# Rescheduling the RMS-scale steps across the first gate/up projections of both SwiGLU blocks

A Trainium2 kernel in Tile, reviewed for correctness before it was run.

## The reference

~~~python
import math
import jax, jax.numpy as jnp
from jax import lax
import numpy as np
D_MODEL = 1024
BATCH = 1
SEQ = 1024
DEPTH = 1
D_FF = 2816
FFN_RES = 0.5
GLA_HEADS = 4
GLA_DK = 128
GLA_DV = 256
GLA_RANK = 16
GLA_TAU = 16.0
DN_HEADS = 8
DN_DK = 128
DN_DV = 128
CONV_K = 4
CHUNK = 64
EPS = 1e-6
GLA_QK = GLA_HEADS * GLA_DK
GLA_V = GLA_HEADS * GLA_DV
DN_QK = DN_HEADS * DN_DK
DN_V = DN_HEADS * DN_DV
IN_SIZES = (GLA_QK, GLA_QK, GLA_V, GLA_V, GLA_RANK,
            DN_QK, DN_QK, DN_V, DN_V, DN_HEADS, DN_HEADS,
            D_MODEL, D_MODEL)
D_IN = sum(IN_SIZES)
kernel_name = "macaron_gla_gdn_gated_merge"
def rms_norm(x, w):
    xf = x.astype(jnp.float32)
    xf = xf * lax.rsqrt(jnp.mean(xf * xf, axis=-1, keepdims=True) + EPS)
    return xf.astype(x.dtype) * w
def head_rms_norm(o, w, heads):
    b, t, _ = o.shape
    oh = o.reshape(b, t, heads, -1)
    oh = oh * lax.rsqrt(jnp.mean(oh * oh, axis=-1, keepdims=True) + EPS) * w.astype(jnp.float32)
    return oh.reshape(b, t, -1)
def swiglu(h, w_gate, w_up, w_down):
    return (jax.nn.silu(h @ w_gate) * (h @ w_up)) @ w_down
def to_chunks(t, heads):
    b, T, _ = t.shape
    return t.reshape(b, T // CHUNK, CHUNK, heads, -1).transpose(0, 3, 1, 2, 4)
def scalar_chunks(t):
    b, T, h = t.shape
    return t.reshape(b, T // CHUNK, CHUNK, h).transpose(0, 3, 1, 2)
def from_chunks(t):
    b, h, n, c, d = t.shape
    return t.transpose(0, 2, 3, 1, 4).reshape(b, n * c, h * d)
def causal_depthwise_conv(x, w):
    c = x.shape[-1]
    return lax.conv_general_dilated(
        x, w[:, None, :], window_strides=(1,), padding=[(CONV_K - 1, 0)],
        dimension_numbers=("NWC", "WIO", "NWC"), feature_group_count=c)
def gla_attention(q, k, v, log_a):
    f32 = jnp.float32
    q = to_chunks(q.astype(f32), GLA_HEADS) * GLA_DK ** -0.5
    k = to_chunks(k.astype(f32), GLA_HEADS)
    v = to_chunks(v.astype(f32), GLA_HEADS)
    b = jnp.cumsum(to_chunks(log_a.astype(f32), GLA_HEADS), axis=3)
    b_last = b[:, :, :, -1:, :]
    causal = jnp.tril(jnp.ones((CHUNK, CHUNK), bool))
    q_in = q * jnp.exp(b)
    scores = jnp.einsum("bhnid,bhnjd->bhnij", q_in, k * jnp.exp(-b))
    scores = jnp.where(causal, scores, 0.0)
    o_intra = jnp.einsum("bhnij,bhnjv->bhniv", scores, v)
    k_state = k * jnp.exp(b_last - b)
    a_chunk = jnp.exp(b_last[:, :, :, 0, :])
    def step(S, xs):
        qc, kc, vc, ac = xs
        o = jnp.einsum("bhcd,bhdv->bhcv", qc, S)
        S = S * ac[..., None] + jnp.einsum("bhcd,bhcv->bhdv", kc, vc)
        return S, o
    bsz = q.shape[0]
    S0 = jnp.zeros((bsz, GLA_HEADS, GLA_DK, GLA_DV), f32)
    xs = (jnp.moveaxis(q_in, 2, 0), jnp.moveaxis(k_state, 2, 0),
          jnp.moveaxis(v, 2, 0), jnp.moveaxis(a_chunk, 2, 0))
    _, o_inter = lax.scan(step, S0, xs)
    return from_chunks(o_intra + jnp.moveaxis(o_inter, 0, 2))
def gated_delta_attention(q, k, v, g, beta):
    f32 = jnp.float32
    q = to_chunks(q.astype(f32), DN_HEADS)
    k = to_chunks(k.astype(f32), DN_HEADS)
    q = q * lax.rsqrt(jnp.sum(q * q, -1, keepdims=True) + EPS) * DN_DK ** -0.5
    k = k * lax.rsqrt(jnp.sum(k * k, -1, keepdims=True) + EPS)
    v = to_chunks(v.astype(f32), DN_HEADS)
    G = jnp.cumsum(scalar_chunks(g.astype(f32)), axis=-1)
    beta = scalar_chunks(beta.astype(f32))[..., None]
    causal = jnp.tril(jnp.ones((CHUNK, CHUNK), bool))
    strict = jnp.tril(jnp.ones((CHUNK, CHUNK), bool), k=-1)
    decay = jnp.exp(jnp.where(causal, G[..., :, None] - G[..., None, :], -jnp.inf))
    k_beta = k * beta
    kk = jnp.einsum("bhnid,bhnjd->bhnij", k_beta, k) * decay
    M = jnp.eye(CHUNK, dtype=f32) + jnp.where(strict, kk, 0.0)
    rhs = jnp.concatenate([v * beta, k_beta * jnp.exp(G)[..., None]], axis=-1)
    sol = lax.linalg.triangular_solve(M, rhs, left_side=True, lower=True, unit_diagonal=True)
    u, w = sol[..., :DN_DV], sol[..., DN_DV:]
    qk = jnp.einsum("bhnid,bhnjd->bhnij", q, k) * decay
    q_dec = q * jnp.exp(G)[..., None]
    G_last = G[..., -1:]
    k_state = k * jnp.exp(G_last - G)[..., None]
    g_chunk = jnp.exp(G_last[..., 0])
    def step(S, xs):
        qdc, qkc, uc, wc, kc, gc = xs
        v_new = uc - jnp.einsum("bhcd,bhdv->bhcv", wc, S)
        o = jnp.einsum("bhcd,bhdv->bhcv", qdc, S) + jnp.einsum("bhij,bhjv->bhiv", qkc, v_new)
        S = S * gc[..., None, None] + jnp.einsum("bhcd,bhcv->bhdv", kc, v_new)
        return S, o
    bsz = q.shape[0]
    S0 = jnp.zeros((bsz, DN_HEADS, DN_DK, DN_DV), f32)
    xs = tuple(jnp.moveaxis(t, 2, 0) for t in (q_dec, qk, u, w, k_state, g_chunk))
    _, o = lax.scan(step, S0, xs)
    return from_chunks(jnp.moveaxis(o, 0, 2))
def hybrid_mixer(h, w_in, w_gla_gate, b_gla_gate, conv_w, dn_a_log, dn_dt_bias,
                 gla_head_norm, dn_head_norm, w_out):
    proj = h @ w_in
    cuts = [int(c) for c in np.cumsum(IN_SIZES)[:-1]]
    (gq, gk, gv, gr, glr, dq, dk, dv, dgate, dbeta, da, merge_a, merge_b) = jnp.split(proj, cuts, axis=-1)
    log_a = jax.nn.log_sigmoid(glr @ w_gla_gate + b_gla_gate).astype(jnp.float32) / GLA_TAU
    o_a = gla_attention(gq, gk, gv, log_a)
    o_a = head_rms_norm(o_a, gla_head_norm, GLA_HEADS) * jax.nn.silu(gr)
    qkv = jax.nn.silu(causal_depthwise_conv(jnp.concatenate([dq, dk, dv], axis=-1), conv_w))
    dq, dk, dv = qkv[..., :DN_QK], qkv[..., DN_QK:2 * DN_QK], qkv[..., 2 * DN_QK:]
    g = -jnp.exp(dn_a_log.astype(jnp.float32)) * jax.nn.softplus((da + dn_dt_bias).astype(jnp.float32))
    beta = jax.nn.sigmoid(dbeta)
    o_b = gated_delta_attention(dq, dk, dv, g, beta)
    o_b = head_rms_norm(o_b, dn_head_norm, DN_HEADS) * jax.nn.silu(dgate)
    y = jax.nn.sigmoid(merge_a) * o_a + jax.nn.sigmoid(merge_b) * o_b
    return y.astype(h.dtype) @ w_out
def setup_inputs(seed: int = 0) -> dict:
    key = jax.random.key(seed)
    ks = jax.random.split(key, 24)
    L = DEPTH
    f32 = jnp.float32
    def dense(k, fan_in, shape):
        return jax.random.normal(k, shape, f32) * fan_in ** -0.5
    def gain(k, shape):
        return 1.0 + 0.02 * jax.random.normal(k, shape, f32)
    dt = jnp.exp(jax.random.uniform(ks[11], (L, DN_HEADS), f32, math.log(1e-3), math.log(1e-1)))
    return {
        "x": jax.random.normal(ks[0], (BATCH, SEQ, D_MODEL), f32),
        "ffn1_norm": gain(ks[1], (L, D_MODEL)),
        "ffn1_w_gate": dense(ks[2], D_MODEL, (L, D_MODEL, D_FF)),
        "ffn1_w_up": dense(ks[3], D_MODEL, (L, D_MODEL, D_FF)),
        "ffn1_w_down": dense(ks[4], D_FF, (L, D_FF, D_MODEL)),
        "mix_norm": gain(ks[5], (L, D_MODEL)),
        "w_in": dense(ks[6], D_MODEL, (L, D_MODEL, D_IN)),
        "w_gla_gate": dense(ks[7], GLA_RANK, (L, GLA_RANK, GLA_QK)),
        "b_gla_gate": 0.1 * jax.random.normal(ks[8], (L, GLA_QK), f32),
        "conv_w": dense(ks[9], CONV_K, (L, CONV_K, 2 * DN_QK + DN_V)),
        "dn_a_log": jnp.log(jax.random.uniform(ks[10], (L, DN_HEADS), f32, 1.0, 16.0)),
        "dn_dt_bias": dt + jnp.log(-jnp.expm1(-dt)),
        "gla_head_norm": gain(ks[12], (L, GLA_DV)),
        "dn_head_norm": gain(ks[13], (L, DN_DV)),
        "w_out": dense(ks[14], D_MODEL, (L, D_MODEL, D_MODEL)),
        "ffn2_norm": gain(ks[15], (L, D_MODEL)),
        "ffn2_w_gate": dense(ks[16], D_MODEL, (L, D_MODEL, D_FF)),
        "ffn2_w_up": dense(ks[17], D_MODEL, (L, D_MODEL, D_FF)),
        "ffn2_w_down": dense(ks[18], D_FF, (L, D_FF, D_MODEL)),
        "final_norm": gain(ks[19], (D_MODEL,)),
    }
def reference(x, ffn1_norm, ffn1_w_gate, ffn1_w_up, ffn1_w_down, mix_norm, w_in,
              w_gla_gate, b_gla_gate, conv_w, dn_a_log, dn_dt_bias, gla_head_norm,
              dn_head_norm, w_out, ffn2_norm, ffn2_w_gate, ffn2_w_up, ffn2_w_down,
              final_norm):
    h = x
    for layer in range(DEPTH):
        h = h + FFN_RES * swiglu(rms_norm(h, ffn1_norm[layer]), ffn1_w_gate[layer],
                                 ffn1_w_up[layer], ffn1_w_down[layer])
        h = h + hybrid_mixer(rms_norm(h, mix_norm[layer]), w_in[layer], w_gla_gate[layer],
                             b_gla_gate[layer], conv_w[layer], dn_a_log[layer], dn_dt_bias[layer],
                             gla_head_norm[layer], dn_head_norm[layer], w_out[layer])
        h = h + FFN_RES * swiglu(rms_norm(h, ffn2_norm[layer]), ffn2_w_gate[layer],
                                 ffn2_w_up[layer], ffn2_w_down[layer])
    return rms_norm(h, final_norm)
_drawn_inputs = setup_inputs
def setup_inputs(seed=0):
    import zlib
    import numpy as np
    out = dict(_drawn_inputs(seed))
    spreads = {}
    factors = {'ffn1_norm': 5.222,
     'mix_norm': 3.413,
     'b_gla_gate': 4.49,
     'gla_head_norm': 31.164,
     'dn_head_norm': 28.932,
     'ffn2_norm': 21.067,
     'final_norm': 8.042}
    for name, (base, spread) in spreads.items():
        noise = np.random.default_rng([zlib.crc32(name.encode()), seed]).standard_normal(out[name].shape)
        drawn = base * np.exp(spread * noise) if base else spread * noise
        out[name] = __import__('jax').numpy.asarray(drawn.astype(out[name].dtype))
    for name, factor in factors.items():
        out[name] = (out[name] * factor).astype(out[name].dtype)
    return out
~~~

## The kernel before

This version passed the check below.

Parts that the change does not touch are left out, as marked.

~~~python
from contextlib import ExitStack, nullcontext
import concourse.bass as bass
import concourse.tile as tile
from concourse import mybir
from concourse._compat import with_exitstack
F32 = mybir.dt.float32
F32R = mybir.dt.float32r
I32 = mybir.dt.int32
AF = mybir.ActivationFunctionType
ALU = mybir.AluOpType
PSUM = bass.MemoryType.PSUM
DRAM = bass.MemoryType.DRAM
P = 128
T = 1024
D = 1024
FF = 2816
KT = D // P
NF = FF // P
EPS = 1e-6
NEG = -1e30
NCH = T // P
QSQ = (EPS * P) ** 0.5
D0 = [18, 19]
DCH = [[20, 16, 21, 17], [0, 2, 1, 3], [4, 6, 5, 7], [8, 10, 9, 11]]
DTAIL = [12, 13, 14, 15]
HALVES = ((0, 512), (512, 512))
LO, HI = slice(0, 512), slice(512, 1024)
FIRST = ((0, 256), (256, 256), (512, 512))
LAST = ((0, 512), (512, 256), (768, 256))
OBLOCKS = [[0, 1, 2, 3], [4, 5, 6, 7]]
C_ID, C_ONE, C_TRI, C_MIN, C_N = 0, 128, 256, 384, 512
P_F1, P_MX, P_F2, P_FN, P_GN, P_DN, P_BG, P_CW, P_AL, P_DT, P_N = (
    0, 8, 16, 24, 32, 34, 35, 39, 135, 136, 137)
ORDER = (0, 2, 4, 6, 1, 3, 5, 7)
PLAIN = (0, 1, 3, 5, 7)
GATES = ((), (), (), (), (), (), (4, 5), (6, 7))
SMALL = 0
U_DK, U_DQ, U_DV, U_GK, U_GQ, U_GV, U_GR, U_MA, U_DG, U_MB = (
    1, 9, 17, 25, 29, 33, 41, 49, 57, 65)
N_UNITS = 73
# ... lines 41 to 58 left out
):
    nc = tc.nc
    const = ctx.enter_context(tc.tile_pool(name="const", bufs=1))
    dram = ctx.enter_context(tc.tile_pool(name="dram", bufs=1, space=DRAM))
    xn = ctx.enter_context(tc.tile_pool(name="xn", bufs=1))
    wp = ctx.enter_context(tc.tile_pool(name="wp", bufs=4))
    rp = ctx.enter_context(tc.tile_pool(name="rp", bufs=2, side="right"))
    nc.scalar.preload_act_table_set("sqrt_and_others")
    cs = const.tile([P, C_TRI], F32, name="cs")
    prw = const.tile([P, 160], F32, name="pr")
# ... lines 69 to 76 left out
    ones = cs[:, C_ONE:C_ONE + P]
    stp = ctx.enter_context(ExitStack())
    banks = {}
    def divide(**bufs):
        stp.close()
        banks.update(bufs, pool=stp.enter_context(
            tc.tile_pool(name="pp", bufs=1, space=PSUM, reuse_waits="tile")))
    def psum(tag, n):
        return banks["pool"].tile([P, n], F32, name=tag, tag=tag, bufs=banks[tag])
    def ptile():
        return psum("ps", T)
    def bank():
        return psum("q", 512)
    divide(ps=2, q=4)
    def load_unit(src, keep=None, stage=None):
        res = []
        for hf in range(2):
            raw = stage() if stage else rp.tile([P, 512], F32, name="raw", tag="raw", bufs=2)
            nc.sync.dma_start(out=raw, in_=src[:, hf * 512:hf * 512 + 512])
            if keep is None:
                wh = wp.tile([P, 512], F32R, name="wh", tag="wh")
                wl = wp.tile([P, 512], F32R, name="wl", tag="wl")
            else:
                wh, wl = keep[:, 0, hf], keep[:, 1, hf]
            with tc.high_priority(offset=400):
                nc.scalar.copy(out=wh, in_=raw)
                nc.vector.tensor_sub(out=wl, in0=raw, in1=wh.bitcast(F32))
            res += [(wh[:, k * P:(k + 1) * P], wl[:, k * P:(k + 1) * P]) for k in range(4)]
        return res
    def split(src, hi, lo, eng=None):
        a = nc.scalar.copy(out=hi, in_=src)
        b = (eng or nc.vector).tensor_sub(out=lo, in0=src, in1=hi.bitcast(F32))
        return a.ins, b.ins
    def dense(ps, wcols, xs, m=P, segs=None, at=None, steps=None):
        n = len(wcols)
        groups = [[g] for g in segs] if segs else [HALVES]
        for group in groups:
            for i in range(n):
                (wh, wl), (xh, xl) = wcols[i], xs[i]
                for a, (w, x) in enumerate(((wh, xl), (wl, xh), (wh, xh))):
                    for s0, sn in group:
                        sl = slice(s0, s0 + sn)
                        mm = nc.tensor.matmul(out=ps[:m, sl], lhsT=w[:, :m], rhs=x[:, sl],
                                              start=(i == 0 and a == 0), stop=(i == n - 1 and a == 2))
                if at is not None and i in at:
                    advance(steps, mm.ins)
    def advance(steps, ins):
        try:
            steps.send(ins)
        except StopIteration:
            pass
    def dense_pair(items, xs, segs, pre=None, steps=None, ats=((4,), (2,)), when=0):
        for i, g in enumerate(segs):
            if pre:
                steps = pre(g) or steps
            for (ps, w, m), at in zip(items, ats):
                dense(ps, w, xs, m, (g,), at if steps and i == when else None, steps)
    def rsqrt_newton(pool, v, n, tag, bufs=None):
        y = pool.tile([P, n], F32, name=tag, tag=tag, bufs=bufs)
        t = pool.tile([P, n], F32, name=tag + "q", tag=tag + "q", bufs=bufs)
        nc.vector.tensor_scalar(out=t.bitcast(I32), in0=v.bitcast(I32), scalar1=1, scalar2=None,
                                op0=ALU.arith_shift_right)
        nc.vector.tensor_scalar(out=y.bitcast(I32), in0=t.bitcast(I32), scalar1=-1, scalar2=0x5f3759df,
                                op0=ALU.mult, op1=ALU.add)
        for _ in range(3):
            nc.vector.tensor_mul(out=t, in0=y, in1=y)
            nc.vector.scalar_tensor_tensor(out=t, in0=v, scalar=-0.5, in1=t, op0=ALU.mult, op1=ALU.mult)
            nc.vector.scalar_tensor_tensor(out=y, in0=t, scalar=1.5, in1=y, op0=ALU.add, op1=ALU.mult)
        return y
    def pinned(ins):
        return tc.issue_after(ins) if ins else nullcontext()
    def run(steps):
        while True:
            try:
                next(steps)
            except StopIteration as e:
                return e.value
    def rms_steps(h, seg, tp):
        s0, sn = seg
        sl, nb = slice(s0, s0 + sn), sn // P
        accs = []
        for k in range(KT):
            sq = tp("acc" if k < 2 else "sq")
            if k in (0,1):
                nc.gpsimd.tensor_mul(out=sq[:, :sn], in0=h[k][:, sl], in1=h[k][:, sl])
            else:
                nc.scalar.activation(out=sq[:, :sn], in_=h[k][:, sl], func=AF.Square)
            if k < 2:
                accs.append(sq)
            else:
                eng = nc.gpsimd if k in (4,) else nc.vector
                eng.tensor_add(out=accs[k % 2][:, :sn], in0=accs[k % 2][:, :sn], in1=sq[:, :sn])
        pin = yield
        vp = bank()
        with pinned(pin):
            for c in range(nb):
                for i in range(2):
                    nc.tensor.matmul(out=vp[:, c:c + 1], lhsT=accs[i][:, c * P:(c + 1) * P], rhs=ones[:, :1],
                                     start=(i == 0), stop=(i == 1))
        v, y, t = (tp(n)[:, :nb] for n in ("nv", "ny", "nt"))
        nc.scalar.activation(out=t, in_=vp[:, :nb], func=AF.Sqrt, scale=1.0 / D, bias=epsb)
        nc.vector.tensor_scalar(out=v, in0=vp[:, :nb], scalar1=1.0 / D, scalar2=EPS, op0=ALU.mult, op1=ALU.add)
        nc.vector.reciprocal(out=y, in_=t)
        nc.vector.tensor_mul(out=t, in0=y, in1=y)
        nc.vector.scalar_tensor_tensor(out=t, in0=t, scalar=-0.5, in1=v, op0=ALU.mult, op1=ALU.mult)
        nc.vector.scalar_tensor_tensor(out=y, in0=t, scalar=1.5, in1=y, op0=ALU.add, op1=ALU.mult)
        pin = yield
# ... lines 184 to 190 left out
    def norm_steps(h, seg, wcol, res, tp, y=None):
        s0, sn = seg
        sl = slice(s0, s0 + sn)
        if y is None:
            y = yield from rms_steps(h, seg, tp)
        for k in range(KT):
            if s0 == 0:
                res.append(new_x(k))
            n = tp("nx")[:, :sn]
            nc.vector.scalar_tensor_tensor(out=n, in0=h[k][:, sl], scalar=pr[:, wcol + k:wcol + k + 1], in1=y,
                                           op0=ALU.mult, op1=ALU.mult)
            norm_end[:] = split(n, res[k][0][:, sl], res[k][1][:, sl], nc.gpsimd if k % 2 else nc.vector)[1:]
    def scale_split(h, k, seg, wcol, res):
        sl = slice(seg[0], seg[0] + seg[1])
        if seg[0] == 0:
            res.append(new_x(k))
        hi, lo = (t[:, sl] for t in res[k])
        w = pr[:, wcol + k:wcol + k + 1]
# ... lines 209 to 226 left out
    def new_x(k):
        return (xn.tile([P, T], F32R, name=f"xh{k}", tag=f"xh{k}"),
                xn.tile([P, T], F32R, name=f"xl{k}", tag=f"xl{k}"))
    def block_units(blocks):
        base, units = 0, []
        for b in blocks:
            nd = 8 // len(b)
            units.append([(base + i, i * nd, nd) for i in range(KT // nd)])
            base += KT // nd
        return units
    def accumulate(wd, units, acts, h, scale, seg=None, step=None, held=None):
        nb = len(acts)
        for i, (ui, d0, nd) in enumerate(units):
            w = held[i] if held else load_unit(wd[ui])
            for dd in range(nd):
                cols = [w[j * nd + dd] for j in range(nb)]
                hd = h[d0 + dd]
                ps = ptile()
                dense(ps, cols, acts, segs=seg and (seg,))
                sl = slice(seg[0], seg[0] + seg[1]) if seg else slice(0, T)
                with tc.high_priority(offset=600 if seg else 0):
# ... lines 248 to 251 left out
    def hold(wd, units, tp):
        return [load_unit(wd[ui], tp.tile([P, 2, 2, 512], F32R, name=n, tag=n))
                for (ui, _, _), n in zip(units, ("t3h", "t3l", "t4h", "t4l"))]
    def s_tile(tp):
        return tp.tile([P, T], F32, name="s", tag="s", bufs=2)
    def norm_space(tp):
        w = [t[:, i * 512:i * 512 + 512] for t in (s_tile(tp), s_tile(tp)) for i in range(2)]
        for n, b in (("sr", 2), ("wt", 2), ("c11", 1), ("c21", 1), ("c22", 1)):
            w += [tp.tile([P, 512], F32, name=n, tag=n, bufs=b) for _ in range(b)]
        slots = {"acc": w[:4], "sq": w[4:8], "nx": w[8:]}
        nv, ny = ([tp.tile([P, 8], F32, name=n, tag=n, bufs=2) for _ in range(2)] for n in ("nv", "ny"))
        slots.update(nv=[t[:, :4] for t in nv], nt=[t[:, 4:] for t in nv], ny=[t[:, :4] for t in ny])
        used = {}
        def get(name):
            i = used.get(name, 0)
            used[name] = i + 1
            return slots[name][i % len(slots[name])]
        return get
    recent = []
    def strassen_products(tp, xs, tmp, corner, raws, place=bank, pool_steps=3, tq=None):
        comb = {}
        def tile512(n):
            return tp.tile([P, 512], F32, name=n, tag=n)
        def sums_own():
            for c in ("t2", "t3", "t4"):
                comb[c] = [(tq or tp).tile([P, 4, 512], F32R, name=c + p, tag=c + p) for p in "hl"]
            for k in range(4):
                def join(out, r, sl, eng):
                    eng.tensor_add(out=out, in0=xs[r][0][:, sl].bitcast(F32), in1=xs[r][1][:, sl].bitcast(F32))
                    return out
                b12 = join(corner(), k, HI, nc.vector)
# ... lines 283 to 291 left out
        def sums_inplace(k, tile):
            eng = nc.gpsimd if k < pool_steps else nc.vector
            hi, lo = xs[k][0][:, HI], xs[k][1][:, HI]
            v = tile(eng)
            eng.tensor_add(out=v, in0=lo.bitcast(F32), in1=hi.bitcast(F32))
            for t in xs[k]:
                eng.tensor_sub(out=v, in0=v, in1=t[:, LO].bitcast(F32))
            split(v, hi, lo, eng)
        def strassen(u0, u1, out, mid=None, early=False, begin=(None, None), last_sb=False):
# ... lines 301 to 308 left out
            def product(ps, w, xpart, first=False):
                wh = wp.tile([P, 512], F32R, name="wh", tag="wh")
                wl = wp.tile([P, 512], F32R, name="wl", tag="wl")
                with tc.high_priority(offset=400):
                    recent[:] = split(w, wh, wl)
                for k in range(4):
                    c = slice(k * P, k * P + P)
                    xh, xl = xpart(k)
                    for a, (p, q) in enumerate(((wh, xl), (wl, xh), (wh, xh))):
                        nc.tensor.matmul(out=ps, lhsT=p[:, c], rhs=q, start=(first and k == 0 and a == 0),
                                         stop=(k == 3 and a == 2), skip_group_check=not first)
            def keep(name, ps):
                t = tile512(name)
                with tc.high_priority(offset=400):
                    marks[0] = nc.scalar.copy(out=t, in_=ps).ins
                return t
            def add(t, ps):
                with tc.high_priority(offset=400):
                    marks[1] = nc.vector.tensor_add(out=t, in0=t, in1=ps).ins
                return t
            def part(r, sl):
                return lambda k: [t[:, sl] for t in xs[r + k]]
            def own(c):
                return lambda k: [t[:, k] for t in comb[c]]
            marks = [None, None]
            y = place()
            product(y, a11, part(0, LO), True)
            if begin[0]:
                begin[0]()
            c11 = keep("c11", y)
            q = place()
            product(q, a12, part(4, LO), True)
            if begin[1]:
                begin[1]()
            add(c11, q)
            out(0, LO, c11, q)
            s1 = combine(tmp(), a21, a22, ALU.add)
            combine(a21, a11, a21, ALU.subtract)
            combine(a11, s1, a11, ALU.subtract)
            combine(a12, a12, a11, ALU.subtract)
            if mid and early:
                mid(marks)
            product(y, a11, own("t2"))
            c21 = keep("c21", y)
            z = place()
            product(z, a21, own("t3"), True)
            c22 = keep("c22", z)
            if mid and not early:
                mid(marks)
            product(y, s1, part(0, HI))
            out(1, HI, add(c22, y), c22)
            product(z, a22, own("t4"))
            out(1, LO, add(c21, z), c21)
            product(y, a12, part(4, HI))
            if last_sb:
                out(0, HI, keep("c11", y), None)
            else:
                out(0, HI, y, tile512("c11"))
        return sums_own, sums_inplace, strassen
    def ffn(h, xs, wg, wu, wd, tq, tp, ysc, first, last, pre, steps, after):
        def act_tiles():
            return [tq.tile([P, T], F32R, name=n, tag=n, bufs=2) for n in ("ah", "al")]
        def gate_up(j):
            gps, ups = ptile(), ptile()
            if j == 0:
                dense_pair(((gps, load_unit(wg[j]), P), (ups, load_unit(wu[j], stage=stage), P)), xs, first, pre, steps,
                           ((4,), (1, 5)), len(first) - 1)
            else:
                dense(gps, load_unit(wg[j]), xs)
                dense(ups, load_unit(wu[j]), xs)
            a = s_tile(tp)
            if j == 0:
                b = tq.tile([P, T], F32, name="al", tag="al", bufs=2)
                with tc.high_priority(offset=400):
                    nc.scalar.copy(out=a, in_=gps)
                    nc.scalar.copy(out=b, in_=ups)
                gps, ups = a, b
            nc.vector.tensor_mul(out=a, in0=ysc, in1=gps)
            nc.scalar.activation(out=a, in_=a, func=AF.Silu)
            nc.vector.tensor_mul(out=a, in0=a, in1=ysc)
            done[:] = [nc.vector.tensor_mul(out=a, in0=a, in1=ups).ins]
            nc.sync.dma_start(out=a_d[j], in_=a)
        done = []
        a_d = dram.tile([NF, P, T], F32, name="a_d")
        def stage():
            return tp.tile([P, 512], F32, name="sr", tag="sr", bufs=2)
        def raws():
            return ([rp.tile([P, 512], F32, name="raw", tag="raw", bufs=2) for _ in range(2)] +
                    [stage() for _ in range(2)])
        def weight_sum():
            return tp.tile([P, 512], F32, name="wt", tag="wt", bufs=2)
        sums_own, sums_inplace, strassen = strassen_products(tp, xs, weight_sum, weight_sum, raws, pool_steps=2, tq=tq)
        def gate_up2(j):
            ss = [s_tile(tp), s_tile(tp)]
            def put_gate(i, sl, c, _):
                s, y = ss[i][:, sl], ysc[:, sl]
                with tc.high_priority(offset=400):
                    nc.vector.tensor_mul(out=s, in0=y, in1=c)
                    nc.scalar.activation(out=s, in_=s, func=AF.Silu)
                    nc.gpsimd.tensor_mul(out=s, in0=s, in1=y)
            strassen(wg[j], wg[j + 1], put_gate)
            hs = []
            def put_up(i, sl, c, _):
                s = ss[i][:, sl]
                with tc.high_priority(offset=400):
                    nc.vector.tensor_mul(out=s, in0=s, in1=c)
                    if j == D0[0]:
                        if not hs:
                            hs.extend(zip(act_tiles(), act_tiles()))
                        split(s, hs[0][i][:, sl], hs[1][i][:, sl])
            strassen(wu[j], wu[j + 1], put_up)
            if j < D0[0]:
                for i in (1, 0):
                    nc.sync.dma_start(out=a_d[j + i], in_=ss[i])
            return list(zip(*hs)) if hs else ss
        def part_steps(k, ss, ops):
            (b11, b12), (b21, b22) = ([t[:, LO], t[:, HI]] for t in ss)
            def keep(n, b):
                split(b, *(o[k] for o in ops[n]))
            def at(n):
                pins = ()
                for _ in range(n):
                    pins = yield
                stack = ExitStack()
                for p in pins or ():
                    stack.enter_context(tc.issue_after(p))
                return stack
            with (yield from at(2)):
                keep("b22", b22)
                nc.gpsimd.tensor_sub(out=b22, in0=b22, in1=b12)
                nc.gpsimd.tensor_sub(out=b12, in0=b12, in1=b11)
            with (yield from at(2)):
                keep("b11", b11)
                keep("b21", b21)
            with (yield from at(1)):
                keep("t3", b22)
                nc.gpsimd.tensor_add(out=b11, in0=b22, in1=b11)
            with (yield from at(1)):
                keep("t1", b12)
                nc.gpsimd.tensor_sub(out=b21, in0=b21, in1=b11)
            with (yield from at(1)):
                keep("t2", b11)
            with (yield from at(1)):
                keep("t4", b21)
        def chunk_ops(c):
            names = ("b11", "b21", "t2", "t3", "t1", "t4", "b22")
            res = {}
            for i, n in enumerate(names):
                if c % 2:
                    res[n] = [[t[:, k] for k in range(2)] for t in
                              (xn.tile([P, 2, 512], F32R, name=f"x{p}{i}", tag=f"x{p}{i}") for p in "hl")]
                elif i < 6:
                    m = ("t2h", "t2l", "t3h", "t3l", "t4h", "t4l")[i]
                    t = tq.tile([P, 4, 512], F32R, name=m, tag=m)
                    res[n] = [[t[:, 2 * p + k] for k in range(2)] for p in range(2)]
                else:
                    res[n] = [[tp.tile([P, 512], F32R, name=m, tag=m, bufs=bf) for m, bf in q]
                              for q in ((("c11", 1), ("c21", 1)), (("c22", 1), ("wt", 2)))]
            return res
        def prepare(c, ops, first=None):
            parts = [first] if first else []
            for k in range(len(parts), 2):
                ss = [p.tile([P, T], F32, name=n, tag=n, bufs=2)
                      for p, n in (((tq, "ah"), (tq, "al")) if k and c else ((tp, "s"), (tp, "s")))]
                for i in range(2):
                    nc.sync.dma_start(out=ss[i], in_=a_d[DCH[c][2 * i + k]])
                parts.append(ss)
            for k in range(2):
                yield from part_steps(k, parts[k], ops)
        def down(u, ops, h0, h1, steps):
            r1 = rp.tile([P, 512], F32, name="raw", tag="raw", bufs=2)
            r2 = tp.tile([P, 512], F32, name="sr", tag="sr", bufs=2)
            for i, t in enumerate((r1, r2)):
                nc.sync.dma_start(out=t, in_=u[:, i * 512:i * 512 + 512])
            w = tp.tile([P, 512], F32, name="wt", tag="wt", bufs=2)
            A, B = slice(0, 256), slice(256, 512)
            def load(t, n=512):
                wh = wp.tile([P, 512], F32R, name="wh", tag="wh")
                wl = wp.tile([P, 512], F32R, name="wl", tag="wl")
# ... lines 488 to 491 left out
                return wh, wl
            def product(ps, w, half, op, first=False):
                for k in range(2):
                    c = slice(half * 256 + k * P, half * 256 + k * P + P)
                    oh, ol = op[0][k], op[1][k]
                    for a, (p, q) in enumerate(((w[0], ol), (w[1], oh), (w[0], oh))):
                        nc.tensor.matmul(out=ps, lhsT=p[:, c], rhs=q, start=(first and k == 0 and a == 0),
                                         stop=(k == 1 and a == 2), skip_group_check=not first)
            def put(hd, sl, ps):
                with tc.high_priority(offset=400):
# ... lines 502 to 533 left out
        with tc.issue_after(done[0]):
            at = [tq.tile([P, T], F32, name="ah", tag="ah", bufs=2) for _ in range(2)]
            for i in range(4):
                sums_inplace(i, lambda eng: at[i % 2][:, (LO, HI)[i // 2]])
        for j in range(2, NF - 4, 2):
            gate_up2(j)
# ... lines 540 to 545 left out
        run(prep)
        for c in range(len(DCH)):
            prep = None
            if c + 1 < len(DCH):
                nops = chunk_ops(c + 1)
                prep = prepare(c + 1, nops)
# ... lines 552 to 559 left out
        for n in ("t2h", "t2l"):
            t = tq.tile([P, 4, 512], F32R, name=n, tag=n).rearrange("p (j a) t -> p j (a t)", j=2)
            kept.append([t[:, k] for k in range(2)])
        for i, j in enumerate(DTAIL):
            t = s_tile(tp)
            nc.sync.dma_start(out=t, in_=a_d[j])
            acts.append([x[i] for x in kept] if i < 2 else act_tiles())
            split(t, *acts[-1])
        tail = [(2 + 4 * len(DCH) + i, 2 * i, 2) for i in range(4)]
        prev = (tail, acts)
        sqrt_table()
# ... lines 571 to 575 left out
    h_d = dram.tile([P, KT, T], F32, name="h_d")
    y_d = dram.tile([KT, P, T], F32, name="y_d")
    def pool(st, name, bufs=1, **kw):
        return st.enter_context(tc.tile_pool(name=name, bufs=bufs, reuse_waits="tile", **kw))
    with ExitStack() as st:
# ... lines 581 to 583 left out
        ha = hp.tile([P, KT, T], F32, name="ha")
# ... lines 585 to 588 left out
        load_x(FIRST[0])
        xs, xs2 = [], []
        ysc = tp.tile([P, T], F32, name="ysc", tag="ysc")
        ns = norm_space(tp)
        def begin1(seg):
            if seg[0]:
                load_x(seg)
            for k in range(KT):
                scale_split(h, k, seg, P_F1, xs)
            if seg == FIRST[-1]:
                steps = scale_steps(h, ysc, ns)
# ... lines 600 to 602 left out
        def between(seg, ns):
# ... lines 604 to 608 left out
            start.extend([ptile(), ptile()])
            dense_pair(((start[0], load_unit(win[SMALL]), 72), (start[1], load_unit(win[U_DK]), P)), xs2, HALVES,
                       steps=steps)
        ffn(h, xs, g1, u1, d1, tq, tp, ysc, FIRST, HALVES, begin1, None, between)
        with tc.high_priority(offset=-4000):
            for k in range(KT):
                nc.gpsimd.dma_start(out=h_d[:, k], in_=ha[:, k])
    with ExitStack() as st:
        with ExitStack() as stm:
            ys, h, tq = mixer(stm, st, tc, pool, start, xs2, load_unit, dense, ptile, bank, rsqrt_newton, split, new_x,
                           accumulate, block_units(OBLOCKS), dram, pr, ident, ones, cst, eye, wlr, win,
                           wout, y_d, h_d, sqrt_table, strassen_products, rp, psum, divide, recent, pinned, run)
        tp = pool(st, "t2")
        xs = []
        ns = norm_space(tp)
        units = block_units(OBLOCKS)[1]
        held = hold(wout, units, tq)
        ysc = tp.tile([P, T], F32, name="ysc", tag="ysc")
        for seg in HALVES:
            accumulate(wout, units, ys[4:], h, 1.0, seg, lambda k: scale_split(h, k, seg, P_F2, xs), held=held)
        steps = scale_steps(h, ysc, ns)
        next(steps)
        res = []
        def finish(seg, ns):
# ... lines 633 to 635 left out
            for k in range(KT):
                if s0 == 0:
                    res.append(xn.tile([P, T], F32, name=f"o{k}", tag=f"xh{k}"))
# ... lines 639 to 641 left out
                (nc.sync if k % 2 else nc.scalar).dma_start(out=out[k, :, sl], in_=o)
        ffn(h, xs, g2, u2, d2, tq, tp, ysc, HALVES, LAST, None, steps, finish)
def mixer(st, sto, tc, pool, start, xs, load_unit, dense, ptile, bank, rsqrt_newton, split, new_x, accumulate,
          ounits, dram, pr, ident, ones, cst, eye, wlr, win, wout, y_d, h_d, sqrt_table, strassen_products, rp, psum, divide, recent, pinned, run):
# ... lines 646 to 654 left out
    def big(tag, bufs=None, shape=None):
        p = cur[0] if cur else me if tag in early else mb
        return p.tile(shape or [P, T], F32, name=tag, tag=tag, bufs=bufs)
    def project(u, at=None, steps=None):
        if u == U_DK:
            return start[1]
        ps = ptile()
        dense(ps, load_unit(win[u]), xs, at=at if steps else None, steps=steps)
        return ps
    def v3(t, n=NCH):
        return t.rearrange("p (n i) -> p n i", n=n)
    ph = mp.tile([P, 99], F32, name="ph")
# ... lines 667 to 676 left out
    def half():
        return sp.tile([P, 512], F32, name="h", tag="h", bufs=4)
    def q4(t):
        return t.rearrange("p (n i) -> p n i", n=4)
    def conv_silu(u, c0, put, at=None, steps=None):
        ps = project(u, at, steps)
        for hf in range(2):
            t0, t1 = hf * 512, hf * 512 + 512
# ... lines 685 to 745 left out
    def delta_decay(i):
# ... lines 747 to 750 left out
        db = sp.tile([P, NCH, 2], F32, name="db", tag="db", bufs=2)
        nc.vector.tensor_copy(out=db, in_=ngt[:, h, :].unsqueeze(2).broadcast_to([P, NCH, 2]))
        nc.vector.tensor_add(out=db[0:64, :, 1], in0=db[0:64, :, 1], in1=gla[0:64])
        kdec = sp.tile([P, NCH], F32, name="kdec", tag="kdec", bufs=2)
        nc.vector.tensor_add(out=kdec, in0=db[:, :, 1], in1=glb)
        nc.scalar.activation(out=kdec, in_=kdec, func=AF.Exp)
        gl = sp.tile([P, NCH], F32, name="glast", tag="glast", bufs=2)
# ... lines 758 to 767 left out
        gla_c = sp.tile([P, NCH], F32, name="glac", tag="glac", bufs=2)
# ... lines 769 to 773 left out
    def delta_prep(i, kq, kdec, em, res):
# ... lines 775 to 777 left out
        ssk = sp.tile([P, NCH], F32, name="ssk", tag="ssk", bufs=2)
        for b in range(2):
# ... lines 780 to 782 left out
            for n in range(4):
                c = b * 4 + n
                jk = sp.tile([P, P], F32, name="jk", tag="jk", bufs=1)
# ... lines 786 to 791 left out
        cj = sp.tile([P, NCH], F32, name="cj", tag="cj", bufs=2)
# ... lines 793 to 814 left out
        l_d = dram.tile([32, 32, 32], F32, name=f"l_d{h}")
        x_d = dram.tile([2, 32, 32, 32], F32, name=f"x_d{h}")
# ... lines 817 to 824 left out
        for j in range(31):
            r, m = 31 - j, min(j + 1, 8)
            tmp = mp.tile([P, 256], F32, name="itmp", tag="itmp", bufs=1)
# ... lines 828 to 848 left out
    def delta_v(i, kq, gb, rs, res, steps):
# ... lines 850 to 853 left out
        def put_v(hf, acc, sg):
            nc.vector.scalar_tensor_tensor(out=acc, in0=sg, scalar=1.0, in1=acc, op0=ALU.add, op1=ALU.mult)
            vs.append(acc)
        conv_silu(U_DV + h, (16 + h) * 4, put_v, (1,3,), steps)
        pin = yield
# ... lines 859 to 894 left out
    def delta_rec(kq, qsq, vt3, gl, kst, qk, cj, yi):
        kT, qT = kq[:, :, 0, :], kq[:, :, 1, :]
        yi3, kst3, qk3 = v3(yi), v3(kst), v3(qk)
        S = None
        oT = big("oT", 3)
        for b in range(2):
            qo = bank()
            for n in range(4):
                c = b * 4 + n
                rw = sp.tile([P, 256], F32, name="rw", tag="Sg", bufs=2)
                if S is None:
                    r = vt3[:, c, :]
                else:
# ... lines 908 to 915 left out
                oc = qo[:, n * P:(n + 1) * P]
                nc.tensor.matmul(out=oc, lhsT=w, rhs=qk3[:, c, :], start=True, stop=(S is None))
                if S is not None:
                    nc.tensor.matmul(out=oc, lhsT=S, rhs=qT[:, c, :], start=False, stop=True)
                if c < NCH - 1:
                    q = bank()
                    nc.tensor.matmul(out=q[:, :P], lhsT=kst3[:, c, :], rhs=w, start=True, stop=True)
                    s2 = sp.tile([P, P], F32, name="S", tag="S", bufs=2)
                    if S is None:
                        nc.vector.tensor_copy(out=s2, in_=q[:, :P])
                    else:
                        nc.vector.scalar_tensor_tensor(out=s2, in0=S, scalar=gl[:, c:c + 1], in1=q[:, :P],
                                                       op0=ALU.mult, op1=ALU.add)
                    S = s2
# ... lines 930 to 937 left out
    def gla_pre(h):
# ... lines 939 to 941 left out
        wl = sp.tile([96, P], F32, name="wl", tag="wl", bufs=1)
        wr = sp.tile([96, P], F32R, name="wr", tag="wr", bufs=1)
# ... lines 944 to 957 left out
        bl = sp.tile([P, 2, NCH], F32, name="bl", tag="bl", bufs=2)
        nc.vector.tensor_copy(out=bl, in_=b4[:, :, :, 63].rearrange("p n a -> p a n"))
        f = sp.tile([P, NCH], F32, name="f", tag="f", bufs=2)
# ... lines 961 to 968 left out
        return la, kt, f
    def gla_in(h, pre, mid=None):
        vtok = big("vtok", 1, [P, NCH, 256])
        parts = []
        def put_v(i, sl, c, _):
            if len(parts) < 2:
                turn(i, sl, c)
            parts.append((i, sl, c))
        def turn(i, sl, c):
            q = bank()
# ... lines 979 to 985 left out
        def put_kq(i, sl, c, _):
            with tc.high_priority(offset=400):
                if i:
                    la = pre[0]
                    nc.vector.scalar_tensor_tensor(out=la[:, sl], in0=c, scalar=P ** -0.5, in1=la[:, sl],
                                                   op0=ALU.mult, op1=ALU.mult)
                else:
                    kt = pre[1]
                    nc.vector.tensor_mul(out=kt[:, sl], in0=kt[:, sl], in1=c)
        strassen(win[U_GV + 2 * h], win[U_GV + 2 * h + 1], put_v, mid, h == 0, last_sb=True)
        strassen(win[U_GK + h], win[U_GQ + h], put_kq, begin=(rest(1), rest(0)))
        return vtok
    def gla_rec(la, kt, f, vtok):
# ... lines 999 to 1001 left out
        S = None
        for b in range(2):
# ... lines 1004 to 1023 left out
            for n in range(4):
                c = b * 4 + n
                for a in range(2):
                    oc = qo[a][:, n * P:(n + 1) * P]
                    nc.tensor.matmul(out=oc, lhsT=vtok[:, c, a * P:(a + 1) * P], rhs=sc3[:, n, :],
                                     start=True, stop=(S is None))
                    if S is not None:
                        nc.tensor.matmul(out=oc, lhsT=S[:, a * P:(a + 1) * P], rhs=qt3[:, c, :],
                                         start=False, stop=True)
                if c < NCH - 1:
                    q = bank()
                    nc.tensor.matmul(out=q[:, :256], lhsT=kh3[:, n, :], rhs=vtok[:, c, :], start=True, stop=True)
                    s2 = sp.tile([P, 256], F32, name="Sg", tag="Sg", bufs=2)
                    if S is None:
                        nc.vector.tensor_copy(out=s2, in_=q[:, :256])
                    else:
                        nc.vector.scalar_tensor_tensor(out=s2, in0=S, scalar=f[:, c:c + 1], in1=q[:, :256],
                                                       op0=ALU.mult, op1=ALU.add)
                    S = s2
            cc = slice(b * 512, b * 512 + 512)
            sqs = []
            for a in range(2):
                sq = half()
                nc.scalar.activation(out=sq, in_=qo[a], func=AF.Square, scale=1.0 / 16)
                sqs.append(sq)
            nc.vector.scalar_tensor_tensor(out=sqs[0], in0=sqs[0], scalar=EPS / P, in1=sqs[1], op0=ALU.add, op1=ALU.add)
            fac = out_rms(sqs[0])
# ... lines 1051 to 1054 left out
    def gate_pair(us, um, o, mid=None, early=False, new=False):
        def put(i, sl, c, sg):
            with tc.high_priority(offset=400):
                nc.scalar.activation(out=sg, in_=c, func=AF.Tanh, scale=0.5)
                fresh = new and sl.start not in halves
                if fresh:
                    halves.add(sl.start)
# ... lines 1062 to 1074 left out
    lr_d = dram.tile([96, T], F32, name="lr_d")
# ... lines 1076 to 1089 left out
    nea = mp.tile([P, 1], F32, name="nea")
# ... lines 1091 to 1099 left out
    g_d = dram.tile([8, T], F32, name="g_d")
    nc.sync.dma_start(out=g_d, in_=sm[64:72])
    masks = mp.tile([P, C_N - C_TRI], F32, name="masks")
    nc.scalar.dma_start(out=masks, in_=cst[:, C_TRI:])
    tri, minmask = masks[:, :P], masks[:, P:]
    beta = mp.tile([P, 8, NCH], F32, name="beta")
    ngt = mp.tile([P, 8, NCH], F32, name="ngt")
# ... lines 1107 to 1121 left out
    run(delta_prep(0, kq0, kdec, em, preps))
    kqs.append(delta_kq(1, 0))
    delta_kq(1, 1, kqs[1])
    delta_blocks(em, preps[0][0])
    nd = delta_decay(1)
    outs = []
    for i in range(8):
# ... lines 1129 to 1139 left out
        if i < 6:
            kqs.append(delta_kq(i + 2, 0, None, v))
        else:
            run(v)
# ... lines 1144 to 1151 left out
        else:
            stl.close()
            stl = ExitStack()
            mx = pool(stl, "mx")
        outs.append(delta_rec(kq, qsq, vt3, gl0, kst, qk, cj, yi))
        if i == 0:
            nc.vector.tensor_mul(out=outs[0], in0=outs[0], in1=g0)
# ... lines 1159 to 1164 left out
    sums_own, sums_inplace, strassen = strassen_products(
        mx, xs, lambda: rp.tile([P, 512], F32, name="raw", tag="raw", bufs=2),
        lambda: rp.tile([P, 512], F32, name="raw", tag="raw", bufs=2),
        lambda: [mx.tile([P, 512], F32, name="sr", tag="sr", bufs=4) for _ in range(4)],
# ... lines 1169 to 1174 left out
    str_ = ExitStack()
    cur.append(pool(str_, "ma", side="right"))
    def load_y(t):
        yd = big("yd", 2)
# ... lines 1179 to 1183 left out
    lrs = cur[0].tile([P, T], F32R, name="lrs", tag="lrs")
# ... lines 1185 to 1197 left out
    for g in range(4):
# ... lines 1199 to 1202 left out
        for t in (2 * g, 2 * g + 1):
            if t not in yds:
                yds[t] = load_y(t)
                if t not in PLAIN:
                    gate_pair(U_DG + t, U_MB + t, yds[t], None if og else rec, True)
        for a in range(2):
# ... lines 1209 to 1222 left out
    for p, tag in ((cur[0], "vtok"), (mx, "t2h")):
        pair = p.tile([P, 2, T], F32, name=tag, tag=tag)
# ... lines 1225 to 1229 left out
    for t in range(8):
        ys.append(new_x(t))
        split(raw[t], *ys[t])
    str_.close()
# ... lines 1234 to 1236 left out
    h = [hp.tile([P, T], F32, name=f"h{k}", tag=f"h{k}") for k in range(KT)]
# ... lines 1238 to 1246 left out
def _ffn_down(w):
# ... lines 1248 to 1250 left out
    for c in DCH:
        res.append(b[c].reshape(2, 2, P, 4, 2, P).transpose(3, 2, 4, 0, 1, 5).reshape(4, P, 8 * P))
    res.append(_down_units(w, [DTAIL]))
    return np.ascontiguousarray(np.concatenate(res))
def _down_units(w, blocks):
# ... lines 1256 to 1258 left out
    for b in blocks:
        nd = 8 // len(b)
        blk = w[b[0]:b[-1] + 1].reshape(len(b), P, KT // nd, nd * P)
        res.append(blk.transpose(2, 1, 0, 3).reshape(KT // nd, P, 8 * P))
    return np.ascontiguousarray(np.concatenate(res))
def kernel(**inputs):
    import numpy as np
    import concourse.bacc as _bacc
    from concourse.bass_utils import run_bass_kernel_spmd as _run
    a = {n: np.asarray(v) for n, v in inputs.items()}
    f4 = np.float32
    cst = np.zeros((P, C_N), f4)
# ... lines 1271 to 1295 left out
    ins = {
        "xT": np.ascontiguousarray(a["x"][0].T).reshape(KT, P, T),
        "cst": cst, "eye": eye, "par": par,
        "wlr": np.tile(np.concatenate([a["w_gla_gate"][0], np.zeros((16, 512), f4)]), (3, 1)),
# ... lines 1300 to 1305 left out
    for n, v in ins.items():
        arrays[f"in_{n}"] = v
        args.append(nc.dram_tensor(f"in_{n}", v.shape, mybir.dt.from_np(v.dtype), kind="ExternalInput").ap())
    args.append(nc.dram_tensor("out", (KT, P, T), F32, kind="ExternalOutput").ap())
# ... lines 1310 to 1315 left out
~~~

## The change

The row-scale computation (sum of squares, inverse root, broadcast into `ysc`) runs as a generator whose tensor-engine pieces are pinned behind chosen projection matmuls. The change spreads these pieces further apart, so that the tensor engine does not stall on the vector and scalar work between them. The first two pieces go behind contraction step 2 of the first gate and step 6 of the first up projection. The third moves into the gate projection of block 1, with the generator handed over through a small list named `later`.

~~~diff
--- before.py
+++ after.py
@@ -124,12 +124,14 @@
         try:
             steps.send(ins)
         except StopIteration:
             pass
-    def dense_pair(items, xs, segs, pre=None, steps=None, ats=((4,), (2,)), when=0):
+    def dense_pair(items, xs, segs, pre=None, steps=None, ats=((4,), (2,)), when=0, later=None):
         for i, g in enumerate(segs):
             if pre:
                 steps = pre(g) or steps
+            if later is not None and i == when:
+                later.append(steps)
             for (ps, w, m), at in zip(items, ats):
                 dense(ps, w, xs, m, (g,), at if steps and i == when else None, steps)
     def rsqrt_newton(pool, v, n, tag, bufs=None):
         y = pool.tile([P, n], F32, name=tag, tag=tag, bufs=bufs)
@@ -371,11 +373,11 @@
         def gate_up(j):
             gps, ups = ptile(), ptile()
             if j == 0:
                 dense_pair(((gps, load_unit(wg[j]), P), (ups, load_unit(wu[j], stage=stage), P)), xs, first, pre, steps,
-                           ((4,), (1, 5)), len(first) - 1)
+                           ((2,), (6,)), len(first) - 1, later)
             else:
-                dense(gps, load_unit(wg[j]), xs)
+                dense(gps, load_unit(wg[j]), xs, at=(4,) if later else None, steps=later and later[0])
                 dense(ups, load_unit(wu[j]), xs)
             a = s_tile(tp)
             if j == 0:
                 b = tq.tile([P, T], F32, name="al", tag="al", bufs=2)
@@ -387,9 +389,9 @@
             nc.scalar.activation(out=a, in_=a, func=AF.Silu)
             nc.vector.tensor_mul(out=a, in0=a, in1=ysc)
             done[:] = [nc.vector.tensor_mul(out=a, in0=a, in1=ups).ins]
             nc.sync.dma_start(out=a_d[j], in_=a)
-        done = []
+        done, later = [], []
         a_d = dram.tile([NF, P, T], F32, name="a_d")
         def stage():
             return tp.tile([P, 512], F32, name="sr", tag="sr", bufs=2)
         def raws():
~~~

## The check

The check is the build for the chip, then a run in the instruction-level simulator with its race detector on. The run must end, and the outputs must be finite and agree with the reference within bounds. The ways it can end:

A. it passes
B. a data race: two accesses to the same memory (SBUF, PSUM or DRAM) that nothing orders, a PSUM bank conflict among them
C. a semaphore race: a wait that different increments can meet, or an increment or clear that is not ordered with a wait and can change what the wait sees
D. deadlock or hang: instructions wait on each other for ever, whether the build finds the cycle, the simulator stops, or the run times out
E. NaN or inf turns up in an output or on the way
F. wrong values: finite, but they differ from the reference by more than the check allows
G. a read of memory that was never written or still holds another tile's data, or an access out of bounds
H. the build refuses the kernel: no space, an operand or instruction that the hardware rules do not allow, or a check of the builder such as low-precision accumulation
I. the chip stops the program with an error

## The review, before the run

**What moves.** `advance(steps, mm.ins)` emits the generator's next piece at that point of program order. Before, the last segment of `gate_up(0)` sent three times: gate 4, up 1, up 5. Now it sends twice, at gate 2 and up 6. The third send comes from `dense(gps, load_unit(wg[j]), xs, at=(4,) if later else None, ...)` in `gate_up(1)`.

**Plumbing, safe.**
- `later` is bound by `done, later = [], []` before either call. It receives one entry, because `i == when` holds once.
- In the first block `steps = pre(g) or steps` runs before the append, so the entry is the generator. In the second block the generator is passed in.
- With `segs=None`, `dense` has one group, so `at=(4,)` fires once. The total is still three sends.
- The `between` call leaves `later=None` and keeps the default `ats`.

**PSUM, safe.** `divide(ps=2, q=4)` uses two two-bank tiles and four single banks, which is all eight banks. The generator takes `q` banks; the projections take `ps`. Nothing beside the sends in `gate_up` needs `q`. The pin is an earlier tensor-engine instruction, so it closes no cycle.

**Shared slots, safe.** `norm_space` has four `acc` and two each of `nv`, `nt` and `ny`, enough for both halves in flight.

**`ysc`, the doubtful place.** The generator writes it. The first reader is the tail of `gate_up(0)`: `nc.vector.tensor_mul(out=a, in0=ysc, in1=gps)` over all 1024 columns, then `nc.vector.tensor_mul(out=a, in0=a, in1=ysc)`. Tile orders accesses by program order, so a write emitted in `gate_up(1)` cannot feed a read emitted in `gate_up(0)`. It becomes a write-after-read instead. Copying `gps` and `ups` to SBUF at `j == 0` frees PSUM but does not move these reads.

The question is what the third send emits. The body of `scale_steps` is not shown, but the counts constrain it:
- `rms_steps` shows two yields. The default `ats=((4,), (2,))` finishes a primed `norm_steps` in two sends, which fits.
- Both halves run strictly one after the other would need four sends after priming. Three sends passed before, so that shape is excluded.
- Both halves fully in parallel would need two sends, which would make the third send a no-op and `later` pointless.
- Staggered halves, or a shared reduction followed by one broadcast per half, need exactly three. The last send then emits the broadcast and the write of `ysc[:, 512:1024]`.

In the three-send shape, `gate_up(0)` reads 512 columns × 128 partitions of `ysc` before any instruction writes them. In the first FFN, `ysc` is a fresh tile with no earlier write shown for that region, so the simulator holds NaN there. If the final send wrote all of `ysc`, the read would precede the tile's first write altogether.

Nothing later in the shown code repairs this: block 0's activation is stored to `a_d[j]` immediately. Block 1's own tail is safe, because its third send precedes it.

**Numerics and shapes.** Matmul operands, accumulation flags and dtypes are unchanged, so finite wrong values would need stale finite bytes in `ysc`, which is unlikely in the first block.

**Least trust:** the `ysc` read at the end of `gate_up(0)`, now placed before the third send. The pass case rests on the hidden generator finishing in two sends. The same fault might be reported through the NaN it produces.

Chances: A 17, B 1, C 1, D 4, E 16, F 3, G 55, H 2, I 1.

Forecast: G

## The result

The version read memory that it had not written, or went out of bounds.

~~~text
RuntimeError: Attempt to read data for sbuf tensor ysc_91 (id: 9) accessed memory that's partially uninitialized
~~~

## The repair

A later version passed the same check. Against the failing version:

~~~diff
--- before.py
+++ after.py
@@ -370,32 +370,38 @@
     def ffn(h, xs, wg, wu, wd, tq, tp, ysc, first, last, pre, steps, after):
         def act_tiles():
             return [tq.tile([P, T], F32R, name=n, tag=n, bufs=2) for n in ("ah", "al")]
         def gate_up(j):
             gps, ups = ptile(), ptile()
             if j == 0:
                 dense_pair(((gps, load_unit(wg[j]), P), (ups, load_unit(wu[j], stage=stage), P)), xs, first, pre, steps,
                            ((2,), (6,)), len(first) - 1, later)
             else:
-                dense(gps, load_unit(wg[j]), xs, at=(4,) if later else None, steps=later and later[0])
+                dense(gps, load_unit(wg[j]), xs, at=(4,), steps=later[0])
+                later[1]()
                 dense(ups, load_unit(wu[j]), xs)
             a = s_tile(tp)
             if j == 0:
                 b = tq.tile([P, T], F32, name="al", tag="al", bufs=2)
                 with tc.high_priority(offset=400):
                     nc.scalar.copy(out=a, in_=gps)
                     nc.scalar.copy(out=b, in_=ups)
                 gps, ups = a, b
-            nc.vector.tensor_mul(out=a, in0=ysc, in1=gps)
-            nc.scalar.activation(out=a, in_=a, func=AF.Silu)
-            nc.vector.tensor_mul(out=a, in0=a, in1=ysc)
-            done[:] = [nc.vector.tensor_mul(out=a, in0=a, in1=ups).ins]
-            nc.sync.dma_start(out=a_d[j], in_=a)
+            def finish():
+                nc.vector.tensor_mul(out=a, in0=ysc, in1=gps)
+                nc.scalar.activation(out=a, in_=a, func=AF.Silu)
+                nc.vector.tensor_mul(out=a, in0=a, in1=ysc)
+                done[:] = [nc.vector.tensor_mul(out=a, in0=a, in1=ups).ins]
+                nc.sync.dma_start(out=a_d[j], in_=a)
+            if j == 0:
+                later.append(finish)
+            else:
+                finish()
         done, later = [], []
         a_d = dram.tile([NF, P, T], F32, name="a_d")
         def stage():
             return tp.tile([P, 512], F32, name="sr", tag="sr", bufs=2)
         def raws():
             return ([rp.tile([P, 512], F32, name="raw", tag="raw", bufs=2) for _ in range(2)] +
                     [stage() for _ in range(2)])
         def weight_sum():
             return tp.tile([P, 512], F32, name="wt", tag="wt", bufs=2)
~~~

## Which parts matter

Each of these was run through the same check:

- only the part of the repair at lines 379 to 379 (from `dense(gps, load_unit(wg[j]), xs, at=(4,) if later else None, steps=lat`) of the failing version: was refused by the build ("IndexError: list index out of range /   line 1314, in kernel: tile_macaron_hybrid(tc, *args) /   line 615, in tile_macaron_hybrid: ffn(h, xs, g1, u1, d1, tq, tp, ysc, FIRST, HALVES, begin1, None, between)")
- only the part of the repair at lines 388 to 392 (from `nc.vector.tensor_mul(out=a, in0=ysc, in1=gps)`) of the failing version: produced NaN or inf ("NonfiniteError: a_d_105 has 131072 nan elements, 100%")

## Why

**The fault.** The change moves the last send of the scale generator past the code that reads its result. The generator fills `ysc` piece by piece, and `advance(steps, mm.ins)` emits the next piece at that point of the program.

Before the change, the last segment of `gate_up(0)` sent three times: at gate step 4, then at up steps 1 and 5, from `((4,), (1, 5))`. All three came before the tail of `gate_up(0)`. After it, `((2,), (6,))` gives two sends there. The third comes from `gate_up(1)`, in `dense(gps, load_unit(wg[j]), xs, at=(4,) if later else None, steps=later and later[0])`.

The tail of `gate_up(0)` did not move. It still emits `nc.vector.tensor_mul(out=a, in0=ysc, in1=gps)` over all 1024 columns and reads `ysc` again after the Silu. The order of emission is therefore:

- sends one and two
- the two reads of `ysc` for block 0
- the store to `a_d[0]`
- `gate_up(1)` and send three, which writes the rest of `ysc`

Tile derives dependencies from program order, so that last write waits for the earlier read instead of feeding it. The read meets bytes that nothing has written, and the simulator stops with "partially uninitialized" on `ysc_91`. The word "partially" fits a tile of which some bytes were written by then.

**The repair.** The tail becomes the closure `finish`. For `j == 0` it is put away with `later.append(finish)`. `gate_up(1)` calls it through `later[1]()`, after the gate `dense` whose step 4 makes the third send. The reads are now emitted after the write, so Tile sees a true dependency. This cures the fault; the check is not merely silenced. The deferred tail can wait because block 0's `gps` and `ups` are already copied to the SBUF tiles `a` and `b`, which the closure uses.

**Both parts are needed.**

- The `later[1]()` part alone fails with "list index out of range", since `later` then holds only the generator.
- The closure part alone leaves block 0's tail uncalled, so nothing writes `a_d[0]`. The tool reports 131072 NaN elements in `a_d_105`, and 128 × 1024 = 131072 is exactly one block of `a_d`.

**What could stay once the reads moved.** The steps `((2,), (6,))`, the `later` argument of `dense_pair` and the third send in `gate_up(1)` all stay in the version that passes. Replacing `at=(4,) if later else None` by `at=(4,)`, and `later and later[0]` by `later[0]`, changes nothing here, because `later` is never empty by then.

**Not settled.** The body of `scale_steps` is not printed, so which columns of `ysc` the third send writes is inferred. The message does not name the feed-forward block either. The first one is likely, since it runs first and the second has the same order.

## On a chip

Yes, harm is likely: by the code, block 0 would be scaled with whatever bytes lay in the unwritten part of `ysc`, and the wrong activations would go to `a_d[0]` and on into the down projection. Nothing in the printed code would raise an error. No page or run shown says what those SBUF bytes would hold on a chip.

## The review in hindsight

The review was right. The deciding step was "Tile orders accesses by program order, so a write emitted in `gate_up(1)` cannot feed a read emitted in `gate_up(0)`", joined to the count of sends: three before the tail in the old code, two in the new. It also saw that copying `gps` and `ups` does not move the reads of `ysc`.

It reasoned about the hidden generator from the number of sends, and its three-send shape agrees with the message. The exact half, `ysc[:, 512:1024]`, remains an inference. The side case in which the final send writes all of `ysc` fits badly with the word "partially".

One check was thin. The line on shared slots counted the `acc` entries, but `norm_space` cuts them from the two `s` tiles, and `a = s_tile(tp)` in `gate_up(0)` takes one of those slots again before the third send. Whether that send still needs `acc` was not asked. The repaired version keeps that order and passes, so it is no fault.

## What to carry to other kernels

When a generator's pieces are moved to later points of the program, count the resumptions that come before each reader of its result, in emission order. Tile cannot feed a read from a write emitted after it; it only holds the write back until the read is done. If a producer moves past a consumer, move the consumer too, and check that a deferred consumer is really called and that its inputs stay live.
